# A change to a kernel

A Trainium2 kernel in Tile. Each change is traced through the code before it is run; then its result is given, and at the end why.

## The inputs

From the reference program:

~~~python
D_MODEL = 1024
BATCH = 1
SEQ = 256
DEPTH = 2
N_HEADS_MLA = 8
MLA_QK_NOPE = 64
MLA_QK_ROPE = 32
MLA_V = 64
MLA_Q_RANK = 768
MLA_KV_RANK = 256
MLA_QK = MLA_QK_NOPE + MLA_QK_ROPE
N_HEADS_SB = 8
SB_HEAD = 64
N_HEADS_MOBA = 8
MOBA_HEAD = 64
MOBA_BLOCK = 256
MOBA_TOPK = 3
MOBA_Q_CHUNK = 32
Q_BLOCK = 128
ROPE_THETA = 500000.0
PARTIAL_ROPE_DIM = MOBA_HEAD // 4
D_FF = 4 * D_MODEL
N_BRANCH = 3
EPS = 1e-6
NEG_INF = -1e30
W_MLA = N_HEADS_MLA * MLA_V
W_SB = N_HEADS_SB * SB_HEAD
W_MOBA = N_HEADS_MOBA * MOBA_HEAD
IN_SPLITS = (MLA_Q_RANK, MLA_KV_RANK, MLA_QK_ROPE, 3 * W_SB, 3 * W_MOBA, N_BRANCH * D_MODEL)
D_IN = sum(IN_SPLITS)
SPLIT_POINTS = [int(v) for v in np.cumsum(IN_SPLITS)[:-1]]
kernel_name = "hybrid_mla_stickbreak_moba_adaln"
_drawn_inputs = setup_inputs
def setup_inputs(seed: int = 0) -> dict:
    key = jax.random.key(seed)
    ks = jax.random.split(key, 24)
    f32 = jnp.float32
    def nrm(k, shape, fan_in):
        return jax.random.normal(k, shape, f32) * (fan_in ** -0.5)
    def gain(k, shape):
        return 1.0 + 0.02 * jax.random.normal(k, shape, f32)
    L = DEPTH
    return {
        "x": jax.random.normal(ks[0], (BATCH, SEQ, D_MODEL), f32),
        "c": jax.random.normal(ks[1], (BATCH, D_MODEL), f32),
        "positions": jnp.broadcast_to(jnp.arange(SEQ, dtype=jnp.int32)[None, :], (BATCH, SEQ)),
        "w_ada": nrm(ks[2], (L, D_MODEL, 6 * D_MODEL), D_MODEL),
        "b_ada": 0.02 * jax.random.normal(ks[3], (L, 6 * D_MODEL), f32),
        "norm1_g": gain(ks[4], (L, D_MODEL)),
        "norm2_g": gain(ks[5], (L, D_MODEL)),
        "w_in": nrm(ks[6], (L, D_MODEL, D_IN), D_MODEL),
        "q_norm_g": gain(ks[7], (L, MLA_Q_RANK)),
        "w_uq": nrm(ks[8], (L, MLA_Q_RANK, N_HEADS_MLA * MLA_QK), MLA_Q_RANK),
        "kv_norm_g": gain(ks[9], (L, MLA_KV_RANK)),
        "w_ukv": nrm(ks[10], (L, MLA_KV_RANK, N_HEADS_MLA * (MLA_QK_NOPE + MLA_V)), MLA_KV_RANK),
        "w_o_mla": nrm(ks[11], (L, W_MLA, D_MODEL), W_MLA),
        "w_o_sb": nrm(ks[12], (L, W_SB, D_MODEL), W_SB),
        "w_o_moba": nrm(ks[13], (L, W_MOBA, D_MODEL), W_MOBA),
        "w_out": nrm(ks[14], (L, D_MODEL, D_MODEL), D_MODEL),
        "w_ff1": nrm(ks[15], (L, D_MODEL, D_FF), D_MODEL),
        "w_ff2": nrm(ks[16], (L, D_FF, D_MODEL), D_FF),
        "final_norm_g": gain(ks[17], (D_MODEL,)),
    }
def setup_inputs(seed=0):
    import zlib
    import numpy as np
    out = dict(_drawn_inputs(seed))
    spreads = {}
    factors = {'norm1_g': 5.169, 'norm2_g': 2.8, 'q_norm_g': 8.0, 'kv_norm_g': 8.0, 'final_norm_g': 2.905}
    for name, (base, spread) in spreads.items():
        noise = np.random.default_rng([zlib.crc32(name.encode()), seed]).standard_normal(out[name].shape)
        drawn = base * np.exp(spread * noise) if base else spread * noise
        out[name] = __import__('jax').numpy.asarray(drawn.astype(out[name].dtype))
    for name, factor in factors.items():
        out[name] = (out[name] * factor).astype(out[name].dtype)
    return out
~~~

## The kernel

This version passes the check below.

~~~python
import math
from contextlib import ExitStack
import ml_dtypes
import numpy as np
import concourse.bass as bass
import concourse.tile as tile
from concourse import mybir
from concourse._compat import with_exitstack
F32 = mybir.dt.float32
F32R = mybir.dt.float32r
BF = mybir.dt.bfloat16
I32 = mybir.dt.int32
AF = mybir.ActivationFunctionType
OP = mybir.AluOpType
AX = mybir.AxisListType
L = 2
D = 1024
S = 256
KT = D // 128
EPS = 1e-6
NEG = -1e30
TWO_PI = 2.0 * math.pi
PI_SAFE = 3.1415925
MAGIC = 12582912.0
WS, WB, AHEAD = 3, 3, 2
SW = 4, 4
WARM = 20, 6, 12, 4
@with_exitstack
def trunk(ctx, tc, xT, cT, pos, inv, signs, masks, vecs, gfin, wada, win, wkpe, wuq, wukv, wo, wout, wff1, wff2, out):
    nc = tc.nc
    cpool = ctx.enter_context(tc.tile_pool(name="const", bufs=1))
    wpool = ctx.enter_context(tc.tile_pool(name="w", bufs=1))
    big = ctx.enter_context(tc.tile_pool(name="big", bufs=1))
    work = ctx.enter_context(tc.tile_pool(name="work", bufs=1))
    psum = ctx.enter_context(tc.tile_pool(name="psum", bufs=1, space=bass.MemoryType.PSUM))
    def mmps(name):
        return psum.tile([128, 2, 256], F32, name=name, tag="mm", bufs=3)
    def atps(name):
        return psum.tile([128, 2, 512], F32, name=name, tag="at", bufs=2)
    def msps(name):
        return psum.tile([128, 512], F32, name=name, tag="ms", bufs=1)
    def slot(name, dt=F32, shape=(128, 8, 256)):
        return big.tile(list(shape), dt, name=name, tag="slot", bufs=8)
    def t512(name, dt=F32):
        return work.tile([128, 2, 256], dt, name=name, tag="t512", bufs=4)
    def t768(name, dt=F32):
        return work.tile([128, 2, 384], dt, name=name, tag="t768", bufs=4)
    def t256(name):
        return work.tile([128, 256], F32, name=name, tag="t256", bufs=5)
    invs = cpool.tile([128, 2], F32, name="invs")
    x = cpool.tile([128, KT, S], F32, name="x")
    ct = cpool.tile([128, KT], F32, name="ct")
    cb = cpool.tile([128, D], F32, name="cb")
    vec = cpool.tile([128, L, 72], F32, name="vec")
    gf = cpool.tile([128, KT], F32, name="gf")
    posi = work.tile([128, S], I32, name="posi", tag="t256", bufs=5)
    msk = cpool.tile([128, 3, 128], BF, name="msk")
    ident_b, mask_sm, mask_sb = (msk[:, i, :] for i in range(3))
    csr = cpool.tile([128, 4, 128], F32R, name="csr")
    upper, rot_m, rot_b, neg_ones = (csr[:, i, :] for i in range(4))
    ident = cpool.tile([128, 128], F32, name="ident")
    minus = neg_ones.bitcast(F32)
    nc.sync.dma_start(ct, cT)
    nc.sync.dma_start(ident, signs[:, 3, :])
    def bc(ap):
        return ap[:, None, :].to_broadcast([128, 2, ap.shape[-1]])
    tab = cpool.tile([128, 4, S], F32, name="tab")
    cosm, cosb, sinm, sinb = (tab[:, i, :] for i in range(4))
    def table_angles():
        posf = t256("posf")
        nc.vector.tensor_copy(posf, posi)
        c1 = 6.28125
        c2 = np.array([TWO_PI - c1], np.float32).view(np.uint32)
        c2 = float((c2 & np.uint32(0xFFFFF000)).view(np.float32)[0])
        c3 = TWO_PI - c1 - c2
        ang = t512("ang")
        n = t512("turns")
        for i in range(2):
            nc.vector.tensor_scalar(ang[:, i, :], posf, invs[:, i:i + 1], None, op0=OP.mult)
        nc.vector.tensor_scalar(n, ang, 1.0 / TWO_PI, MAGIC, op0=OP.mult, op1=OP.add)
        nc.vector.tensor_scalar(n, n, MAGIC, None, op0=OP.subtract)
        for f in (c1, c2, c3):
            nc.vector.scalar_tensor_tensor(ang, n, -f, ang, op0=OP.mult, op1=OP.add)
        nc.vector.tensor_scalar(ang, ang, PI_SAFE, -PI_SAFE, op0=OP.min, op1=OP.max)
        return ang
    def tables(ang):
        nc.scalar.activation(tab[:, 0:2, :], ang, AF.Abs)
        nc.scalar.activation(tab[:, 2:4, :], ang, AF.Sin)
        nc.scalar.activation(tab[:, 0:2, :], tab[:, 0:2, :], AF.Sin, scale=-1.0, bias=quarter)
        nc.scalar.preload_act_table_set(joint)
    eps = cpool.tile([128, 1], F32, name="eps")
    nc.vector.memset(eps, EPS)
    quarter = cpool.tile([128, 1], F32, name="quarter")
    nc.vector.memset(quarter, math.pi / 2)
    joint = "natural_log_exp_and_others"
    tc.keep_in_program_order(nc.scalar.preload_act_table_set(joint))
    def sigmoid(dst, src, tmp):
        nc.scalar.activation(tmp, src, AF.Abs)
        nc.scalar.activation(tmp, tmp, AF.Exp, scale=-1.0)
        nc.scalar.activation(tmp, tmp, AF.Ln, bias=1.0)
        nc.vector.scalar_tensor_tensor(tmp, src, 0.0, tmp, op0=OP.min, op1=OP.subtract)
        nc.scalar.activation(dst, tmp, AF.Exp)
    tc.no_sync_barrier()
    class Job:
        def __init__(self, src, f, parts, raw=False):
            self.src, self.f, self.parts, self.raw = src, f, parts, raw
    jobs = []
    side = []
    state = {"dma": 0, "split": 0}
    PIECES = 4
    def fetch(i):
        job = jobs[i]
        job.ws = wpool.tile([128, 2048], F32, name="ws", tag="ws", bufs=WS)
        o = 0
        for src in (job.src if isinstance(job.src, list) else [job.src]):
            n = src.shape[-1]
            nc.sync.dma_start(job.ws[:, o:o + n], src)
            o += n
            yield
    def fetch_to(i):
        while state["dma"] <= min(i, len(jobs) - 1):
            for _ in fetch(state["dma"]):
                pass
            state["dma"] += 1
    def split_piece():
        i, pc = divmod(state["split"], PIECES)
        if i >= len(jobs):
            return
        job = jobs[i]
        if job.raw:
            state["split"] += PIECES
            return
        if pc == 0:
            job.wh = wpool.tile([128, 2048], F32R, name="wh", tag="wh", bufs=WB)
            job.wl = wpool.tile([128, 2048], F32R, name="wl", tag="wl", bufs=WB)
        n = job.f // PIECES
        a = slice(pc * n, pc * n + n)
        nc.scalar.activation(job.wh[:, a], job.ws[:, a], AF.Copy)
        nc.vector.tensor_sub(job.wl[:, a], job.ws[:, a], job.wh[:, a].bitcast(F32))
        state["split"] += 1
    def split_to(i, pc):
        while state["split"] < min(PIECES * i + pc, PIECES * len(jobs)):
            split_piece()
    def pump():
        for g in list(side[:2]):
            if g[1] > 0:
                g[1] -= 1
                continue
            try:
                g[1] = next(g[0])
            except StopIteration:
                side.remove(g)
    def drain():
        while side:
            pump()
    def spawn(g):
        side.append([g, 0])
    def run(i):
        job = jobs[i]
        fetch_to(i + WS - 1)
        n = len(job.parts)
        split_to(i, PIECES)
        for j, part in enumerate(job.parts):
            split_to(i + AHEAD, PIECES * j // n + 1)
            part(*((job.ws,) if job.raw else (job.wh, job.wl)))
            split_to(i + AHEAD, PIECES * (j + 1) // n)
            pump()
    def split(dh, dl, src):
        nc.scalar.activation(dh, src, AF.Copy)
        nc.vector.tensor_sub(dl, src, dh.bitcast(F32))
    mods = [cpool.tile([128, 48], F32, name=f"mod{l}") for l in range(L)]
    def ada(l, b, ws):
        for i in range(2):
            w = ws[:, i * D:i * D + D]
            nc.vector.scalar_tensor_tensor(w, w, 1.0, cb, op0=OP.mult, op1=OP.mult,
                                           accum_out=mods[l][:, 2 * b + i:2 * b + i + 1])
        s = slice(2 * b, 2 * b + 2)
        nc.vector.tensor_add(mods[l][:, s], mods[l][:, s], vec[:, l, s])
    def ada_jobs(l, chunk):
        for b in (2 * chunk, 2 * chunk + 1):
            pending.append(Job(wada[l, b], 2048, [lambda ws, b=b: ada(l, b, ws)], raw=True))
    pending = []
    every = {"n": 0, "k": 2}
    def add_job(job):
        jobs.append(job)
        every["n"] += 1
        if pending and every["n"] % every["k"] == 0:
            jobs.append(pending.pop(0))
    def flush():
        while pending:
            jobs.append(pending.pop(0))
    def col(l, sec, kt):
        return mods[l][:, sec * 8 + kt:sec * 8 + kt + 1]
    class Rms:
        def __init__(self, n):
            self.n, self.i, self.acc, self.late = n, 0, None, []
        def square(self, a, b, keep=False):
            sq = t512("sq")
            nc.scalar.activation(sq[:, 0, :], a, AF.Square)
            nc.scalar.activation(sq[:, 1, :], b, AF.Square)
            if keep:
                sq2 = t256("sqs")
                nc.vector.tensor_add(sq2, sq[:, 0, :], sq[:, 1, :])
                self.late.append(sq2)
            elif self.i == 0:
                self.acc = work.tile([128, S], F32, name="sacc", tag="rr", bufs=2)
                nc.vector.tensor_add(self.acc, sq[:, 0, :], sq[:, 1, :])
            else:
                nc.vector.tensor_add(sq[:, 0, :], sq[:, 0, :], sq[:, 1, :])
                nc.vector.tensor_add(self.acc, self.acc, sq[:, 0, :])
            self.i += 1
        def square_late(self, a):
            sq = t256("sql")
            nc.scalar.activation(sq, a, AF.Square)
            self.late.append(sq)
        def sum(self):
            self.ps = mmps("ssum")[:, 0, :]
            terms = ([self.acc] if self.acc is not None else []) + self.late
            for i, t in enumerate(terms):
                nc.tensor.matmul(self.ps, minus, t, start=i == 0, stop=i == len(terms) - 1)
        def root(self):
            v = t256("v")
            y = t256("y")
            nc.scalar.activation(y, self.ps, AF.Ln, scale=-1.0 / self.n, bias=eps)
            nc.vector.tensor_scalar(v, self.ps, -1.0 / self.n, EPS, op0=OP.mult, op1=OP.add)
            nc.scalar.activation(y, y, AF.Exp, scale=-0.5)
            nc.vector.tensor_mul(v, v, y)
            nc.vector.scalar_tensor_tensor(v, v, -0.5, y, op0=OP.mult, op1=OP.mult)
            r = work.tile([128, S], F32, name="rr", tag="rr", bufs=2)
            nc.vector.scalar_tensor_tensor(r, v, 1.5, y, op0=OP.add, op1=OP.mult)
            return r
    hh = cpool.tile([128, KT, S], F32R, name="hh")
    hl = cpool.tile([128, KT, S], F32R, name="hl")
    def x_pair(u):
        return x[:, 2 * u, :], x[:, 2 * u + 1, :]
    def gain(l, gofs, sc, ks=(0, KT), gs=None):
        if gs is None:
            gs = cpool.tile([128, KT], F32, name=f"gs{l}{sc}")
        a, b = ks
        nc.vector.scalar_tensor_tensor(gs[:, a:b], mods[l][:, sc * 8 + a:sc * 8 + b], 1.0,
                                       vec[:, l, gofs + a:gofs + b], op0=OP.add, op1=OP.mult)
        return gs
    def modulate(l, r, gs, sh, ks=range(KT)):
        ts = {}
        for k in list(ks) + [None]:
            if k is not None:
                ts[k] = t256("ht")
                nc.vector.scalar_tensor_tensor(ts[k], x[:, k, :], gs[:, k:k + 1], r, op0=OP.mult, op1=OP.mult)
                nc.scalar.activation(hh[:, k, :], ts[k], AF.Identity, bias=col(l, sh, k))
            if k is None or k > ks[0]:
                b = ks[-1] if k is None else k - 1
                nc.vector.scalar_tensor_tensor(hl[:, b, :], ts[b], col(l, sh, b), hh[:, b, :].bitcast(F32),
                                               op0=OP.add, op1=OP.subtract)
    def mm3(o, wh, wl, ah, al, first, last):
        nc.tensor.matmul(o, wh, ah, start=first, stop=False)
        nc.tensor.matmul(o, wh, al, start=False, stop=False)
        nc.tensor.matmul(o, wl, ah, start=False, stop=last)
    def half(ps, i, wh, wl, kts, ncol, c, ah, al):
        for k in range(kts):
            c0 = k * ncol + c
            mm3(ps[:, i, :], wh[:, c0:c0 + 128], wl[:, c0:c0 + 128], ah[:, k, :], al[:, k, :],
                k == 0, k == kts - 1)
    def job(src, f, kts, act, done, ncol=256, before=None, outer=False):
        cell = {}
        def part(j, i):
            def go(wh, wl):
                if i == 0:
                    if j == 0 and before:
                        before()
                    cell["ps"] = mmps("ps")
                ah, al = act()
                half(cell["ps"], i, wh, wl, kts, ncol, j * 256 + i * 128, ah, al)
                if i == 1:
                    done(cell["ps"], j)
            return go
        def both(wh, wl):
            ps = mmps("ps")
            ah, al = act()
            for k in range(kts):
                for i in range(2):
                    c = k * ncol + i * 128
                    for n, (w, a) in enumerate(((wh, ah), (wh, al), (wl, ah))):
                        nc.tensor.matmul(ps[:, i, :], w[:, c:c + 128], a[:, k, :],
                                         start=i == 0 and k == 0 and n == 0, stop=k == kts - 1 and n == 2,
                                         skip_group_check=True)
            done(ps, 0)
        if outer:
            add_job(Job(src, f, [both]))
            return
        add_job(Job(src, f, [part(j, i) for j in range(min(ncol, 512) // 256) for i in range(2)]))
    def v_job(src, cell, u, done=None):
        st = {}
        def part(t):
            def go(wh, wl):
                if t == 0:
                    if u == 0:
                        cell["v"] = work.tile([128, 2, 512], F32, name="v", tag="v", bufs=2)
                    st["ps"] = mmps("vps")
                ps = st["ps"]
                for k in range(KT):
                    s = slice(k * 256, k * 256 + 256)
                    mm3(ps[:, t, :], hh[:, k, t * 128:t * 128 + 128], hl[:, k, t * 128:t * 128 + 128],
                        wh[:, s], wl[:, s], k == 0, k == KT - 1)
                if t == 1:
                    nc.scalar.activation(cell["v"][:, :, u * 256:u * 256 + 256], ps, AF.Copy)
                    if done:
                        done()
            return go
        add_job(Job(src, 2048, [part(0), part(1)]))
    def v_part(ps, t, wh, wl, o, ks):
        for k in ks:
            s = slice(o, o + 256)
            o += 256
            for n, (a, w) in enumerate(((hh, wh), (hh, wl), (hl, wh))):
                nc.tensor.matmul(ps[:, t, :], a[:, k, t * 128:t * 128 + 128], w[:, s],
                                 start=t == 0 and k == 0 and n == 0,
                                 stop=k == KT - 1 and n == 2, skip_group_check=True)
    def first_jobs(qk_done, sbv, start):
        banks = {}
        def bank(u):
            if u not in banks:
                if u < 4:
                    t = atps("first")
                    for n in range(2):
                        banks[u + n] = t[:, n, :].rearrange("p (a b) -> p a b", b=256)
                else:
                    banks[u] = mmps("first")
            return banks[u]
        def part(u, i, o, q):
            def go(wh, wl):
                ps = bank(u)
                ks = range(2 * q, 2 * q + 2)
                if u < 4:
                    for k in ks:
                        c = o + (k - 2 * q) * 256 + i * 128
                        for n, (w, a) in enumerate(((wh, hh), (wh, hl), (wl, hh))):
                            nc.tensor.matmul(ps[:, i, :], w[:, c:c + 128], a[:, k, :],
                                             start=i == 0 and k == 0 and n == 0,
                                             stop=k == KT - 1 and n == 2, skip_group_check=True)
                    if q == 3 and i:
                        qk_done(u)(ps, 0)
                else:
                    v_part(ps, i, wh, wl, o, ks)
                    if q == 3 and i:
                        if u == 4:
                            sbv["v"] = work.tile([128, 2, 512], F32, name="v", tag="v", bufs=2)
                        nc.scalar.activation(sbv["v"][:, :, (u - 4) * 256:(u - 3) * 256], ps, AF.Copy)
                        if u == 5:
                            start()
            return go
        for q in range(4):
            for us in (range(4), range(4, 6)):
                jobs.append(Job([win[0, u][:, q * 512:q * 512 + 512] for u in us], 512 * len(us),
                                [part(u, i, 512 * (u - us[0]), q) for u in us for i in range(2)]))
    def av(pT, v, p, oh, ol):
        po = mmps("po")
        for h in range(2):
            d = slice(64 * h, 64 * h + 64)
            vc = slice(p * 128 + 64 * h, p * 128 + 64 * h + 64)
            nc.tensor.matmul(po[d, 0, :], v[:, 0, vc], pT[:, h, 0:256], start=True, stop=False,
                             tile_position=(0, 64 * h))
        for h in range(2):
            d = slice(64 * h, 64 * h + 64)
            vc = slice(p * 128 + 64 * h, p * 128 + 64 * h + 64)
            nc.tensor.matmul(po[d, 0, 128:256], v[:, 1, vc], pT[:, h, 256:384], start=False, stop=True,
                             tile_position=(0, 64 * h))
        split(oh[:, p, :], ol[:, p, :], po[:, 0, :])
    def masked(ps, cols, mask, stop):
        nc.tensor.matmul(ps[:, cols], ident_b, mask, start=False, stop=stop, skip_group_check=True)
    def sb_attn(qk, v, p, out):
        z = atps("z")
        for s in range(2):
            for h in range(2):
                d = slice(64 * h, 64 * h + 64)
                q, k = qk[d, 2 * p, :], qk[d, 2 * p + 1, :]
                if s == 0:
                    nc.tensor.matmul(z[:, h, 0:256], k[:, 0:128], q, start=True, stop=False, skip_group_check=True)
                else:
                    nc.tensor.matmul(z[:, h, 256:384], k[:, 128:256], q[:, 128:256], start=False, stop=False,
                                     skip_group_check=True)
        for h in range(2):
            for c in (0, 256):
                masked(z[:, h, :], slice(c, c + 128), mask_sb, True)
        l = t768("l")
        zv = z[:, :, 0:384]
        nc.scalar.activation(l, zv, AF.Abs)
        nc.scalar.activation(l, l, AF.Exp, scale=-1.0)
        nc.scalar.activation(l, l, AF.Ln, bias=1.0)
        nc.vector.scalar_tensor_tensor(l, zv, 0.0, l, op0=OP.max, op1=OP.add)
        lh, ll = t768("lh", F32R), t768("ll", F32R)
        split(lh, ll, l)
        yield 1
        for h in range(2):
            for o, n, w, c in ((0, 256, upper, 0), (128, 128, neg_ones, 256), (256, 128, upper, 256)):
                for t in (lh, ll):
                    nc.tensor.matmul(z[:, h, o:o + n], w, t[:, h, c:c + n], start=False, stop=t is ll,
                                     skip_group_check=True)
        a = t768("a")
        nc.scalar.activation(a, zv, AF.Exp)
        yield 0
        av(a, v, p, *out)
    def sm_attn(qs, ks, v, p, o, scale):
        s = atps("s")
        for h in range(2):
            nc.tensor.matmul(s[:, h, 0:128], qs[h][:, 0:128], ks[h][:, 0:128], start=True, stop=False,
                             skip_group_check=True)
        for h in range(2):
            nc.tensor.matmul(s[:, h, 128:384], qs[h][:, 128:256], ks[h], start=False, stop=False,
                             skip_group_check=True)
        for h in range(2):
            for c in (0, 256):
                masked(s[:, h, :], slice(c, c + 128), mask_sm, True)
        st = work.tile([128, 12], F32, name="st", tag="st", bufs=4)
        nc.vector.tensor_reduce(st[:, 0:2], s[:, :, 0:128], axis=AX.X, op=OP.max)
        nc.vector.tensor_reduce(st[:, 2:4], s[:, :, 128:384], axis=AX.X, op=OP.max)
        nc.vector.tensor_scalar(st[:, 4:8], st[:, 0:4], -scale, None, op0=OP.mult)
        e = t768("e")
        for i, (a, b) in enumerate(((0, 128), (128, 384))):
            for h in range(2):
                c = 2 * i + h
                nc.scalar.activation(e[:, h, a:b], s[:, h, a:b], AF.Exp, scale=scale,
                                     bias=st[:, 4 + c:5 + c], accum_out=st[:, 8 + c:9 + c])
        yield 0
        nc.vector.reciprocal(st[:, 0:4], st[:, 8:12])
        for i, (a, b) in enumerate(((0, 128), (128, 384))):
            for h in range(2):
                c = 2 * i + h
                nc.vector.tensor_scalar(e[:, h, a:b], e[:, h, a:b], st[:, c:c + 1], None, op0=OP.mult)
        yield 0
        pt = atps("pt")
        for h in range(2):
            nc.tensor.transpose(pt[:, h, 0:128], e[:, h, 0:128], ident)
            nc.tensor.transpose(pt[:, h, 128:256], e[:, h, 128:256], ident)
            nc.tensor.transpose(pt[:, h, 256:384], e[:, h, 256:384], ident)
        pT = t768("pT")
        nc.scalar.activation(pT, pt[:, :, 0:384], AF.Copy)
        yield 0
        av(pT, v, p, *o)
    def otile(name):
        t = slot(name, F32R)
        return t[:, 0:4, :], t[:, 4:8, :]
    def hact():
        return hh, hl
    def rope(ps, dst, n, rot, co, si, t1=None):
        raw, rl = t512("raw", F32R), t512("rl", F32R)
        split(raw[:, :n, :], rl[:, :n, :], ps[:, :n, :])
        if t1 is None:
            t1 = t512("t1")
        nc.vector.tensor_mul(t1[:, :n, :], ps[:, :n, :], co[:, None, :].to_broadcast([128, n, S]))
        yield 0
        rp = mmps("rp")
        nc.tensor.matmul(rp[:, :n, :], rot, raw[:, :n, :], start=True, stop=False)
        nc.tensor.matmul(rp[:, :n, :], rot, rl[:, :n, :], start=False, stop=True)
        t2 = t512("t2")
        nc.vector.tensor_mul(t2[:, :n, :], rp[:, :n, :], si[:, None, :].to_broadcast([128, n, S]))
        dst(t1, t2)
    def seam_warm(n):
        if n:
            ps = mmps("warm").rearrange("p a b -> p (a b)")[:, :384]
        for _ in range(n):
            nc.tensor.matmul(ps, ident_b, msk.rearrange("p a b -> p (a b)"), start=True, stop=True)
    def layer(l):
        T = {}
        mark = len(jobs)
        def sb_done(p):
            def done(ps, j):
                if p == 0:
                    T["sbqk"] = slot("sbqk")
                nc.scalar.activation(T["sbqk"][:, 2 * p, :], ps[:, 0, :], AF.Copy, scale=0.125)
                nc.vector.tensor_copy(T["sbqk"][:, 2 * p + 1, :], ps[:, 1, :])
            return done
        sbv, mbv = {}, {}
        def start_sb():
            T["osb"] = otile("osb")
            for p in range(4):
                spawn(sb_attn(T["sbqk"], sbv["v"], p, T["osb"]))
        if l == 0:
            first_jobs(sb_done, sbv, start_sb)
        else:
            for p in range(4):
                job(win[l, p], 2048, KT, hact, sb_done(p), outer=p == 0)
            v_job(win[l, 4], sbv, 0)
            v_job(win[l, 5], sbv, 1, start_sb)
        def mb_done(p):
            def done(ps, j):
                if p == 0:
                    T["mbqk"] = slot("mbqk")
                def fin(t1, t2):
                    nc.vector.tensor_add(t1, t1, t2)
                side.insert(0, [rope(ps, fin, 2, rot_b, cosb, sinb, T["mbqk"][:, 2 * p:2 * p + 2, :]), 0])
            return done
        for c in range(4, 10) if l == 0 else range(6, 12):
            ada_jobs(l, c)
        for p in range(4):
            job(win[l, 6 + p], 2048, KT, hact, mb_done(p))
        def start_mb():
            T["omb"] = otile("omb")
            for p in range(4):
                qs = [T["mbqk"][64 * h:64 * h + 64, 2 * p, :] for h in range(2)]
                ks = [T["mbqk"][64 * h:64 * h + 64, 2 * p + 1, :] for h in range(2)]
                spawn(sm_attn(qs, ks, mbv["v"], p, T["omb"], 0.125))
        v_job(win[l, 10], mbv, 0)
        v_job(win[l, 11], mbv, 1, start_mb)
        def lat_norm(k0, n, gofs):
            lat, lh, ll = T["lat"], T["lh"], T["ll"]
            q = Rms(n * 128)
            for u in range(n // 2):
                q.square(lat[:, k0 + 2 * u, :], lat[:, k0 + 2 * u + 1, :])
                yield 0
            q.sum()
            r = q.root()
            yield 0
            for k in range(n):
                t = t256("lt")
                nc.vector.scalar_tensor_tensor(t, lat[:, k0 + k, :], vec[:, l, gofs + k:gofs + k + 1], r,
                                               op0=OP.mult, op1=OP.mult)
                split(lh[:, k0 + k, :], ll[:, k0 + k, :], t)
                if k % 2:
                    yield 0
        def lat_done(u):
            def done(ps, j):
                if u == 0:
                    T["lat"] = slot("lat")
                    T["lh"] = slot("lath", F32R)
                    T["ll"] = slot("latl", F32R)
                nc.scalar.activation(T["lat"][:, 2 * u:2 * u + 2, :], ps, AF.Copy)
                if u == 0:
                    side.insert(0, [lat_norm(0, 2, 70), 0])
                if u == 3:
                    side.insert(0, [lat_norm(2, 6, 64), 0])
            return done
        for u in range(4):
            job(win[l, 12 + u], 2048, KT, hact, lat_done(u))
        def gate_done(b, u):
            def done(ps, j):
                if u == 0:
                    T["g", b] = slot("gate")
                g = T["g", b][:, 2 * u:2 * u + 2, :]
                sigmoid(g, ps, g)
            return done
        def gates(b):
            for u in range(4):
                job(win[l, 16 + 4 * b + u], 2048, KT, hact, gate_done(b, u))
        def oproj(b, key, mode):
            def done(u2):
                def d(ps, j):
                    if mode == 0 and u2 == 0 and j == 0:
                        T["m"] = slot("merged")
                    if mode == 2 and u2 == 0 and j == 0:
                        T["mh"], T["ml"] = slot("mh", F32R), slot("ml", F32R)
                    m, g = T["m"], T["g", b]
                    s = slice(4 * u2 + 2 * j, 4 * u2 + 2 * j + 2)
                    if mode == 0:
                        nc.vector.tensor_mul(m[:, s, :], g[:, s, :], ps)
                    else:
                        t = t512("otmp")
                        nc.vector.tensor_mul(t, g[:, s, :], ps)
                        nc.vector.tensor_add(m[:, s, :], m[:, s, :], t)
                    if mode == 2:
                        split(T["mh"][:, s, :], T["ml"][:, s, :], m[:, s, :])
                return d
            for u2 in range(2):
                job(wo[l, b, u2], 2048, 4, lambda: T[key], done(u2), ncol=512,
                    before=(drain if mode == 2 and u2 == 0 else None))
        cell = {}
        def kpe(wh, wl):
            T["km"] = slot("km")
            ps = mmps("kpe")
            half(ps, 0, wh, wl, KT, 128, 0, hh, hl)
            def fin(raw, t2):
                nc.vector.tensor_add(raw[:, 0, :], raw[:, 0, :], t2[:, 0, :])
                nc.vector.tensor_copy(T["km"][64:96, :, :], raw[64:96, 0:1, :].to_broadcast([32, 8, 256]))
            side.insert(0, [rope(ps, fin, 1, rot_m, cosm, sinm), 0])
        add_job(Job(wkpe[l], 1024, [kpe]))
        gates(1)
        nope_done = lambda key: lambda u: lambda ps, j: [
            nc.scalar.activation(T[key][0:64, 4 * (u + j) + 2 * i + h, :], ps[64 * h:64 * h + 64, i, :], AF.Copy)
            for i in range(2) for h in range(2)]
        kv = []
        def ukv(j, i):
            def go(wh, wl):
                if i == 0:
                    cell["kn"] = mmps("kn")
                half(cell["kn"], i, wh, wl, 2, 1024, j * 256 + i * 128, T["lh"], T["ll"])
                if i == 1:
                    nope_done("km")(0)(cell["kn"], j)
            return go
        def mla_v(t):
            def go(wh, wl):
                if t == 0:
                    cell["mv"] = work.tile([128, 2, 512], F32, name="mv", tag="v", bufs=2)
                ps = mmps("mvps")
                for k in range(2):
                    s = slice(k * 1024 + 512, k * 1024 + 1024)
                    mm3(ps, T["lh"][:, k, t * 128:t * 128 + 128], T["ll"][:, k, t * 128:t * 128 + 128],
                        wh[:, s], wl[:, s], k == 0, k == 1)
                nc.scalar.activation(cell["mv"][:, t, :], ps.rearrange("p a b -> p (a b)"), AF.Copy)
            return go
        add_job(Job(wukv[l], 2048, [ukv(0, 0), ukv(0, 1), ukv(1, 0), ukv(1, 1), mla_v(0), mla_v(1)]))
        def qlat():
            return T["lh"][:, 2:8, :], T["ll"][:, 2:8, :]
        def qpe_done(ps, j):
            T["qm"] = slot("qm")
            def fin(raw, t2):
                nc.vector.tensor_add(raw, raw, t2)
                for i in range(2):
                    for h in range(4):
                        nc.vector.tensor_copy(T["qm"][64:96, 4 * i + h, :], raw[32 * h:32 * h + 32, i, :])
            side.insert(0, [rope(ps, fin, 2, rot_m, cosm, sinm), 0])
        def start_mla():
            T["omla"] = otile("omla")
            for p in range(4):
                qs = [T["qm"][0:96, 2 * p + h, :] for h in range(2)]
                ks = [T["km"][0:96, 2 * p + h, :] for h in range(2)]
                spawn(sm_attn(qs, ks, cell["mv"], p, T["omla"], 1.0 / math.sqrt(96.0)))
        def qn_done(u):
            def done(ps, j):
                nope_done("qm")(u)(ps, j)
                if u == 1:
                    start_mla()
            return done
        job(wuq[l, 0], 1536, 6, qlat, qpe_done)
        for u in range(2):
            job(wuq[l, 1 + u], 1536, 6, qlat, qn_done(u))
        oproj(1, "osb", 0)
        gates(2)
        oproj(2, "omb", 1)
        gates(0)
        oproj(0, "omla", 2)
        rms = {}
        def x_one(k, ps, sec):
            nc.vector.scalar_tensor_tensor(x[:, k, :], ps, col(l, sec, k), x[:, k, :], op0=OP.mult, op1=OP.add)
        def final(k, sec):
            if l + 1 < L or sec == 2:
                return
            if k == 0:
                rms["xg"] = slot("xg")
            nc.gpsimd.tensor_scalar(rms["xg"][:, k, :], x[:, k, :], gf[:, k:k + 1], None, op0=OP.mult)
        def x_done(u, ps, sec):
            if u == 0:
                rms["q"] = Rms(D)
            for i in range(2):
                x_one(2 * u + i, ps[:, i, :], sec)
                final(2 * u + i, sec)
            rms["q"].square(*x_pair(u))
        def x_last(i, ps, sec):
            def go():
                x_one(6 + i, ps, sec)
                final(6 + i, sec)
                rms["q"].square_late(x[:, 6 + i, :])
            if i == 0:
                go()
            else:
                rms["last"] = go
        def wout_done(u):
            return lambda ps, j: x_done(u, ps, 2)
        def mact():
            return T["mh"], T["ml"]
        def wout_last(i):
            def go(wh, wl):
                ps = mmps("xl")
                half(ps, 0, wh, wl, KT, 256, i * 128, T["mh"], T["ml"])
                x_last(i, ps[:, 0, :], 2)
            return go
        for u in range(3):
            job(wout[l, u], 2048, KT, mact, wout_done(u))
        add_job(Job(wout[l, 3], 2048, [wout_last(0), wout_last(1)]))
        flush()
        def seam(then):
            def go():
                drain()
                tc.no_sync_barrier()
                with tc.manual_schedule():
                    gs = gain(l, 56, 4) if then == 2 else gain(l + 1, 48, 1) if then == 1 else None
                    rms["last"]()
                    if then:
                        seam_warm(SW[0])
                    rms["q"].sum()
                    if then:
                        seam_warm(SW[1])
                    r = rms["q"].root()
                    if then == 2:
                        modulate(l, r, gs, 3)
                    elif then == 1:
                        modulate(l + 1, r, gs, 0)
                    else:
                        for u in range(4):
                            o = t512("out")
                            nc.vector.tensor_mul(o, rms["xg"][:, 2 * u:2 * u + 2, :], bc(r))
                            nc.sync.dma_start(out[:, 2 * u:2 * u + 2, :], o)
                tc.no_sync_barrier()
            return go
        ff = {}
        def f1_done(g, u):
            def done(ps, j):
                if u == 0:
                    ff["h"], ff["l"] = slot("fh", F32R), slot("fl", F32R)
                r = t512("rl")
                nc.scalar.activation(r, ps, AF.Relu)
                s = slice(2 * u, 2 * u + 2)
                nc.scalar.activation(ff["h"][:, s, :], r, AF.Square)
                nc.vector.tensor_mul(r, r, r)
                nc.vector.tensor_sub(ff["l"][:, s, :], r, ff["h"][:, s, :].bitcast(F32))
            return done
        def f2(g, u, i):
            def go(wh, wl):
                if g == 0 and u == 0 and i == 0:
                    ff["acc"] = [atps(f"ff{n}") for n in range(2)]
                if u == 0 and i == 0:
                    ff["cur"] = ff["nh"], ff["nl"]
                fh, fl = ff["cur"]
                if g == 0 and u == 3 and i == 1:
                    ff["xl"] = msps("xl")[:, 0:256]
                own = u == 3 and i == 1
                o = ff["xl"] if own else ff["acc"][u // 2][:, u % 2, i * 256:i * 256 + 256]
                for k in range(KT):
                    c0 = k * 256 + i * 128
                    st = g == 0 and k == 0 and (i == 0 or own)
                    en = g == 3 and k == KT - 1
                    nc.tensor.matmul(o, wh[:, c0:c0 + 128], fh[:, k, :], start=st, stop=False, skip_group_check=True)
                    nc.tensor.matmul(o, wh[:, c0:c0 + 128], fl[:, k, :], start=False, stop=False,
                                     skip_group_check=True)
                    nc.tensor.matmul(o, wl[:, c0:c0 + 128], fh[:, k, :], start=False, stop=en, skip_group_check=True)
                if g == 3 and u == 3:
                    x_last(i, o, 5)
                elif g == 3 and i == 1:
                    x_done(u, ff["acc"][u // 2][:, u % 2, :].rearrange("p (a b) -> p a b", b=256), 5)
            return go
        def ff1(g):
            for u in range(4):
                job(wff1[l, 4 * g + u], 2048, KT, hact, f1_done(g, u), outer=g == 0 and u == 0)
        def ff2(g):
            for u in (0, 2, 1, 3):
                add_job(Job(wff2[l, 4 * g + u], 2048, [f2(g, u, 0), f2(g, u, 1)]))
        hook(len(jobs), seam(2))
        if l == 0:
            for l2, c in ((0, 10), (0, 11), (1, 0), (1, 1), (1, 2), (1, 3), (1, 4), (1, 5)):
                ada_jobs(l2, c)
        ff1(0)
        def latch():
            ff["nh"], ff["nl"] = ff["h"], ff["l"]
        hook(len(jobs), latch)
        ff1(1)
        ff2(0)
        hook(len(jobs), latch)
        ff1(2)
        ff2(1)
        hook(len(jobs), latch)
        ff1(3)
        ff2(2)
        hook(len(jobs), latch)
        ff2(3)
        flush()
        hook(len(jobs), seam(1 if l + 1 < L else 0))
    hooks = {}
    def hook(i, f):
        hooks.setdefault(i, []).append(f)
    for l in range(L):
        layer(l)
    with tc.manual_schedule():
        wsrc = csr[:, 0:2, :].bitcast(BF).rearrange("p a b -> p (a b)")
        nc.gpsimd.memset(wsrc, 0.0)
        neg = t256("neg")
        nc.gpsimd.memset(neg[:, :128], -1.0)
        nc.gpsimd.tensor_copy(neg_ones, neg[:, :128])
        first_ada = {}
        def ada_fetch(q):
            for b in (4 + q, q):
                t = slot("adaw").rearrange("p a b -> p (a b)")
                nc.sync.dma_start(t, wada[0, b])
                first_ada[b] = t
        for h in range(2):
            nc.sync.dma_start(x[:, 4 * h:4 * h + 4, :], xT[:, 4 * h:4 * h + 4, :])
        ada_fetch(0)
        nc.sync.dma_start(vec, vecs)
        fetch_to(1)
        nc.sync.dma_start(invs, inv)
        nc.sync.dma_start(posi, bass.AP(tensor=pos.tensor, offset=pos.offset, ap=[[0, 128], [1, S]]))
        ada_fetch(1)
        fetch_to(2)
        ada_fetch(2)
        wps = mmps("warm").rearrange("p a b -> p (a b)")
        def warm(n):
            for _ in range(n):
                nc.tensor.matmul(wps, wsrc[:, :128], wsrc, start=True, stop=True)
        warm(WARM[0])
        cd = cpool.tile([128, KT], F32, name="cd")
        nc.scalar.activation(cd, ct, AF.Exp, scale=-1.0)
        nc.vector.tensor_scalar(cd, cd, 1.0, None, op0=OP.add)
        nc.vector.reciprocal(cd, cd)
        nc.vector.tensor_mul(cd, cd, ct)
        diag = work.tile([128, KT, 128], F32, name="diag", tag="v", bufs=2)
        for k in range(KT):
            nc.vector.tensor_scalar(diag[:, k, :], ident, cd[:, k:k + 1], -1.0, op0=OP.mult, op1=OP.mult)
        cps = atps("cps")
        for h in range(2):
            nc.tensor.matmul(cps[:, h, :], minus, diag[:, 4 * h:4 * h + 4, :], start=True, stop=True)
        warm(WARM[1])
        rq = Rms(D)
        for u in range(4):
            rq.square(*x_pair(u), keep=True)
            if u in (0, 1):
                nc.scalar.activation(cb[:, 512 * u:512 * u + 512], cps[:, u, :], AF.Copy)
        rq.sum()
        warm(WARM[2])
        ada(0, 4, first_ada[4])
        r = rq.root()
        ada(0, 0, first_ada[0])
        nc.gpsimd.dma_start(csr[:, 0:3, :], signs[:, 0:3, :])
        def start_job(i):
            split_to(i, PIECES)
            for part in jobs[i].parts:
                part(jobs[i].wh, jobs[i].wl)
        gs0 = gain(0, 48, 1, (0, 2))
        for q in range(4):
            if q:
                ada(0, 4 + q, first_ada[4 + q])
                ada(0, q, first_ada[q])
                gain(0, 48, 1, (2 * q, 2 * q + 2), gs0)
            if q < 3:
                split_to(2 * q, 1)
            modulate(0, r, gs0, 0, range(2 * q, 2 * q + 2))
            if q < 3:
                start_job(2 * q)
                start_job(2 * q + 1)
                fetch_to(2 * q + 4)
                if q == 0:
                    ada_fetch(3)
                    nc.sync.dma_start(msk, masks)
                    nc.sync.dma_start(gf, gfin)
                    ang = table_angles()
                if q == 1:
                    tables(ang)
    tc.no_sync_barrier()
    for i in range(6, len(jobs)):
        for f in hooks.get(i, []):
            f()
        run(i)
    for f in hooks.get(len(jobs), []):
        f()
def constants():
    f = np.float32
    sg = np.zeros((128, 4, 128), f)
    mk = np.zeros((128, 3, 128), f)
    p = np.arange(128)
    q, k = p[:, None], p[None, :]
    sg[:, 0] = np.where(q >= k, -1.0, 0.0)
    for i, group, half in ((1, 32, 16), (2, 64, 8)):
        for g0 in range(0, 128, group):
            for j in range(half):
                sg[g0 + half + j, i, g0 + j] = -1.0
                sg[g0 + j, i, g0 + half + j] = 1.0
    sg[:, 3] = np.eye(128, dtype=f)
    mk[:, 0] = np.eye(128, dtype=f)
    mk[:, 1] = np.where(k <= q, 0.0, NEG)
    mk[:, 2] = np.where(q < k, 0.0, NEG)
    theta = f(500000.0)
    inv_m = theta ** (-np.arange(0, 32, 2, dtype=f) / f(32))
    inv_b = theta ** (-np.arange(0, 16, 2, dtype=f) / f(16))
    inv = np.stack([inv_m[p % 16], np.where(p % 64 < 16, inv_b[p % 8], f(0))], axis=1)
    return np.ascontiguousarray(inv, dtype=f), sg, mk.astype(ml_dtypes.bfloat16)
def pack(w, cols, kt=None):
    k, n = w.shape[-2:]
    w = w.reshape(w.shape[:-2] + (k // 128, 128, n // cols, cols))
    ax = list(range(w.ndim - 4))
    b = w.ndim - 4
    w = w.transpose(ax + [b + 2, b + 1, b, b + 3])
    return np.ascontiguousarray(w.reshape(w.shape[:-2] + (-1,)))
def columns(v):
    v = v.reshape(v.shape[:-1] + (-1, 128))
    return np.swapaxes(v, -1, -2)
def layout(i):
    a = {k: np.asarray(v) for k, v in i.items()}
    d = {}
    d["xT"] = np.ascontiguousarray(a["x"][0].T.reshape(KT, 128, S).transpose(1, 0, 2))
    d["cT"] = np.ascontiguousarray(columns(a["c"][0]))
    d["pos"] = np.ascontiguousarray(a["positions"])
    d["inv"], d["signs"], d["masks"] = constants()
    vec = np.concatenate([columns(a[n]) for n in ("b_ada", "norm1_g", "norm2_g", "q_norm_g", "kv_norm_g")], axis=-1)
    d["vecs"] = np.ascontiguousarray(vec.transpose(1, 0, 2))
    d["gfin"] = np.ascontiguousarray(columns(a["final_norm_g"]))
    w = a["w_ada"].reshape(L, D, 24, 2, 128).transpose(0, 2, 4, 3, 1)
    d["wada"] = np.ascontiguousarray(w.reshape(L, 24, 128, 2048))
    w = a["w_in"]
    ql, ckv, kpe, sb, mb, gt = np.split(w, [768, 1024, 1056, 2592, 4128], axis=-1)
    def heads(t):
        q, k, v = np.split(t, 3, axis=-1)
        qk = np.stack([q.reshape(L, D, 4, 128), k.reshape(L, D, 4, 128)], axis=3).reshape(L, D, 1024)
        return np.concatenate([qk, v], axis=-1)
    d["win"] = pack(np.concatenate([heads(sb), heads(mb), ckv, ql, gt], axis=-1), 256)
    d["wkpe"] = pack(np.concatenate([kpe] * 4, axis=-1), 128)[:, 0]
    uq = a["w_uq"].reshape(L, 768, 8, 96)
    d["wuq"] = pack(np.concatenate([uq[..., 64:].reshape(L, 768, 256), uq[..., :64].reshape(L, 768, 512)],
                                   axis=-1), 256)
    ukv = a["w_ukv"].reshape(L, 256, 8, 128)
    d["wukv"] = pack(np.concatenate([ukv[..., :64].reshape(L, 256, 512), ukv[..., 64:].reshape(L, 256, 512)],
                                    axis=-1), 1024)[:, 0]
    d["wo"] = pack(np.stack([a["w_o_mla"], a["w_o_sb"], a["w_o_moba"]], axis=1), 512)
    d["wout"] = pack(a["w_out"], 256)
    d["wff1"] = pack(a["w_ff1"], 256)
    w = a["w_ff2"].reshape(L, 4, 1024, 1024)
    d["wff2"] = np.ascontiguousarray(pack(w, 256).reshape(L, 16, 128, 2048))
    return d
NAMES = ["xT", "cT", "pos", "inv", "signs", "masks", "vecs", "gfin", "wada", "win", "wkpe", "wuq", "wukv", "wo", "wout",
         "wff1", "wff2"]
def kernel(**inputs):
    import concourse.bacc as bacc
    from concourse.bass_utils import run_bass_kernel_spmd
    d = layout(inputs)
    nc = bacc.Bacc("TRN2", target_bir_lowering=False, num_devices=1)
    args = [nc.dram_tensor(n, d[n].shape, mybir.dt.from_np(d[n].dtype), kind="ExternalInput").ap() for n in NAMES]
    o = nc.dram_tensor("outT", (128, KT, S), F32, kind="ExternalOutput").ap()
    with tile.TileContext(nc) as tc:
        trunk(tc, *args, o)
    r = run_bass_kernel_spmd(nc, [{n: d[n] for n in NAMES}], core_ids=[0])
    y = np.asarray(r.results[0]["outT"])
    return np.ascontiguousarray(y.transpose(1, 0, 2).reshape(D, S).T)[None]
~~~

## The check

Each version is built for the chip and then run in the instruction-level simulator with its race detector on. The run must end, and the outputs must be finite and agree with the reference within bounds. A version can fail by a data race, a semaphore race, a deadlock, NaN or inf, wrong values, a read of memory that it has not written, or a refusal by the build. The simulator fills memory that was never written with NaN and refuses most reads of bytes that still belong to an earlier tile. Tile gives a tile its slot at its first write; tiles of one tag take their slots in the order in which the code first writes them, while other ready work may be reordered; a deadlock over slots is found when the kernel is built.

## Change 1, to the kernel above

~~~diff
--- before.py
+++ after.py
@@ -24,7 +24,7 @@
 MAGIC = 12582912.0
 WS, WB, AHEAD = 3, 3, 2
 SW = 4, 4
-WARM = 20, 6, 12, 4
+WARM = 8, 4, 24
 @with_exitstack
 def trunk(ctx, tc, xT, cT, pos, inv, signs, masks, vecs, gfin, wada, win, wkpe, wuq, wukv, wo, wout, wff1, wff2, out):
     nc = tc.nc
@@ -68,20 +68,22 @@
     cosm, cosb, sinm, sinb = (tab[:, i, :] for i in range(4))
     def table_angles():
         posf = t256("posf")
-        nc.vector.tensor_copy(posf, posi)
+        eng = nc.gpsimd
+        angs = [t768("angs").rearrange("p a b -> p (a b)")[:, :512].rearrange("p (a b) -> p a b", b=S) for _ in range(3)]
+        eng.tensor_copy(posf, posi)
         c1 = 6.28125
         c2 = np.array([TWO_PI - c1], np.float32).view(np.uint32)
         c2 = float((c2 & np.uint32(0xFFFFF000)).view(np.float32)[0])
         c3 = TWO_PI - c1 - c2
-        ang = t512("ang")
-        n = t512("turns")
+        ang, n, t = angs
         for i in range(2):
-            nc.vector.tensor_scalar(ang[:, i, :], posf, invs[:, i:i + 1], None, op0=OP.mult)
-        nc.vector.tensor_scalar(n, ang, 1.0 / TWO_PI, MAGIC, op0=OP.mult, op1=OP.add)
-        nc.vector.tensor_scalar(n, n, MAGIC, None, op0=OP.subtract)
+            eng.tensor_scalar(ang[:, i, :], posf, invs[:, i:i + 1], None, op0=OP.mult)
+        eng.tensor_scalar(n, ang, 1.0 / TWO_PI, MAGIC, op0=OP.mult, op1=OP.add)
+        eng.tensor_scalar(n, n, MAGIC, None, op0=OP.subtract)
         for f in (c1, c2, c3):
-            nc.vector.scalar_tensor_tensor(ang, n, -f, ang, op0=OP.mult, op1=OP.add)
-        nc.vector.tensor_scalar(ang, ang, PI_SAFE, -PI_SAFE, op0=OP.min, op1=OP.max)
+            eng.tensor_scalar(t, n, f, None, op0=OP.mult)
+            eng.tensor_sub(ang, ang, t)
+        eng.tensor_scalar(ang, ang, PI_SAFE, -PI_SAFE, op0=OP.min, op1=OP.max)
         return ang
     def tables(ang):
         nc.scalar.activation(tab[:, 0:2, :], ang, AF.Abs)
@@ -199,9 +201,7 @@
             nc.scalar.activation(sq[:, 0, :], a, AF.Square)
             nc.scalar.activation(sq[:, 1, :], b, AF.Square)
             if keep:
-                sq2 = t256("sqs")
-                nc.vector.tensor_add(sq2, sq[:, 0, :], sq[:, 1, :])
-                self.late.append(sq2)
+                self.late += [sq[:, 0, :], sq[:, 1, :]]
             elif self.i == 0:
                 self.acc = work.tile([128, S], F32, name="sacc", tag="rr", bufs=2)
                 nc.vector.tensor_add(self.acc, sq[:, 0, :], sq[:, 1, :])
@@ -776,6 +776,7 @@
         fetch_to(1)
         nc.sync.dma_start(invs, inv)
         nc.sync.dma_start(posi, bass.AP(tensor=pos.tensor, offset=pos.offset, ap=[[0, 128], [1, S]]))
+        ang = table_angles()
         ada_fetch(1)
         fetch_to(2)
         ada_fetch(2)
@@ -828,8 +829,7 @@
                     ada_fetch(3)
                     nc.sync.dma_start(msk, masks)
                     nc.sync.dma_start(gf, gfin)
-                    ang = table_angles()
-                if q == 1:
+                if q == 2:
                     tables(ang)
     tc.no_sync_barrier()
     for i in range(6, len(jobs)):
~~~

### Trace

1. The hunks, in order.
- H1: `WARM = 8, 4, 24`; trip counts of `warm`, which writes `wps` (tag "mm", 3 slots).
- H2: `table_angles` moves from VectorE to GpSimd; `ang`, `n`, `t` become three [128,2,256] views of "t768" tiles (4 slots) in place of two "t512" tiles; the reduction step becomes `tensor_scalar` plus `tensor_sub`.
- H3: `Rms.square(keep=True)` drops the add into a "t256" tile and keeps both halves of the "t512" tile `sq` in `self.late`.
- H4: `ang = table_angles()` is called directly after the `posi` DMA.
- H5: the old call at q == 0 goes; `tables(ang)` moves from q == 1 to q == 2.

2. H1 indices. The uses are `WARM[0]`, `WARM[1]`, `WARM[2]`; no `WARM[3]` appears. Each warm matmul has `start=True, stop=True` on `wps`, which nothing reads. Three entries suffice.

3. H1, "mm" slots. `wps` takes slot one, `rq.sum()` takes a second for `ssum`. `warm(WARM[2])` is the last access of `wps`, before `start_job` asks for `mmps("first")` at u = 4 and u = 5. Counts change, the number of live tiles does not.

4. H2 shapes. A t768 tile is [128,2,384] fp32, 768 elements. `rearrange("p a b -> p (a b)")[:, :512]` then `b=S` yields [128,2,256], elements 0..511 of the row, contiguous. `tables` reads `ang` against `tab[:, 0:2, :]`, also [128,2,256]. Shapes agree.

5. H2 legality. `posi`, `posf`, `invs`, `ang`, `n`, `t` all lie in SBUF, so the rule that GpSimd cannot touch PSUM is met. `tensor_copy(posf, posi)` converts int32 0..255 to fp32 exactly. The pointer scalar `invs[:, i:i + 1]` is [128,1] fp32, the form of `nc.gpsimd.tensor_scalar(rms["xg"]..., gf[:, k:k + 1], None, op0=OP.mult)`. The two-op forms use mult/add and min/max with immediates. `scalar_tensor_tensor` is no longer issued here. Whether the builder accepts every op pair on GpSimd, the Trainium skill does not say; this stays a residual risk.

6. H2, consecutive Pool instructions. The Trainium skill, "GPSIMD Engine Reference", warns that consecutive Pool instructions are no barrier between cores when one reads partitions another core wrote. Every instruction here is elementwise with input and output on the same partitions, so core k reads only what it wrote. The hazard condition is not met.

7. H2 writers before readers. `invs` and `posi` are loaded by the two `dma_start` lines directly above the new call. `ang[:, 0, :]` and `ang[:, 1, :]` are both written in the `for i` loop before `n` reads `ang`. `n` is written whole, `t` is written whole on each trip before `tensor_sub`. Elements 512..767 of each tile are never written and never addressed. No NaN source.

8. H2 arithmetic. Before: (n·(−f)) + ang in fp32. After: t = n·f, ang − t. Negation is exact, so the roundings match. The largest angle is 255·1.0, so n ≤ 41. c1 = 6.28125 = 201/32 gives an exact product; c2 keeps 12 significant bits, times a 6-bit n is exact too. The rounding by `MAGIC`: n is stored as fp32 after the add, then `MAGIC` is subtracted in a separate instruction, so the rounding to an integer takes place. The clamp to ±PI_SAFE stays. Values agree with the old path.

9. "t768" slots. Three of four are taken. Other users are `sb_attn` and `sm_attn`. `start_sb` runs at `u == 5`, `q == 3`, which is job 7 (jobs are q = 0: 0,1; q = 1: 2,3; q = 2: 4,5; q = 3: 6,7). The preamble runs jobs 0..5 only. `n` and `t` end with the GpSimd chain; `ang` ends at `tables(ang)` at q == 2, which precedes job 7. The attention tiles find their slots free.

10. H3, "t512" count. Is four enough? In the preamble, `for u in range(4): rq.square(..., keep=True)` allocates `sq` for u = 0, 1, 2, 3: slots 1, 2, 3, 4, all live until `rq.sum()`. Is any other t512 tile written before the sum? The old `ang` and `turns` are gone from this tag, and `sigmoid`, `rope`, `oproj` come later. The fourth `sq` gets the fourth slot with no wait on a release. The next t512 writer comes after the sum's matmuls in code order, so no cycle forms.

11. H3, the sum. `self.acc` is None, so `terms` has 8 entries. `matmul(self.ps, minus, t, start=i == 0, stop=i == len(terms) - 1)`: i = 0 starts, i = 3 accumulates, i = 7 stops. Each `t` is `sq[:, j, :]`, [128,256] fp32 in SBUF, written by `activation(..., AF.Square)`. The output is 256 columns of one bank. The first-matmul flag clears the bank's bits once, per the Trainium skill, "PSUM — Partial Sum Buffer"; the warm matmuls target another tile and come before and after. The total is −Σx² over 8×128 = 1024 features, matching `Rms(D)`. `keep=True` is used nowhere else.

12. "t256" slots (5). Code order: `neg`, `posi`, `posf`, then `v`, `y` in `root`, then `ht`. `posi` is declared earlier, yet takes its slot at its DMA. `neg` ends at `tensor_copy(neg_ones, ...)`, `posi` at the copy to `posf`, `posf` at the second angle multiply. Peak early count is 3; with `v`, `y` it is at most 5. The four `sqs` tiles are gone and `posi` no longer lives until q == 0, so pressure falls. The releases depend on GpSimd and two DMAs alone.

13. GpSimd queue neighbours. Before the chain: `memset(wsrc)`, `memset(neg)`, `tensor_copy(neg_ones)`. After it: `dma_start(csr[:, 0:3, :], ...)`, which waits for the warm matmuls reading `wsrc`. The chain waits on the `invs` and `posi` DMAs; ahead of them on the sync queue are `ct`, `ident`, `x`, `ada_fetch(0)`, `vec` and `fetch_to(1)` (two of three "ws" slots), none needing a release. The chain waits on nothing later in code, so the queue drains.

14. H5. `tables` at q == 2 sits inside `if q < 3`, so it runs once, with `ang` bound in the enclosing scope. Outside `tables`, `tab` is first read in `rope`, from `mb_done` jobs after job 7. `tables` ends with `preload_act_table_set(joint)`; between q == 1 and q == 2 ScalarE issues only Identity and Copy, so no Exp or Ln meets the Sin set. Removing the old call drops no wait other than its own data edges.

15. Space. No new tag or size: t768, t512 and t256 keep their `bufs`.

16. Weighing. No certain fault was found. The riskiest new access is four `sq` tiles held at once in a four-slot tag, closed by `angs = [t768("angs")...]`, which takes the angle tiles out of "t512", and by `rq.sum()` preceding any further t512 write. A refusal of a GpSimd op form is possible but not shown by the code. The version is expected to pass.

Verdict before the run: it passes the check (chance of passing: 85 in 100).

### Result

The version passed the check.

## Why change 1 passed

A near version read memory that it had not written, or went out of bounds:

~~~text
RuntimeError: Attempt to read data for sbuf tensor posi_76 (id: 12) accessed memory that's uninitialized
~~~

From that version to this one:

~~~diff
--- before.py
+++ after.py
@@ -764,5 +764,4 @@
         nc.gpsimd.memset(neg[:, :128], -1.0)
         nc.gpsimd.tensor_copy(neg_ones, neg[:, :128])
-        ang = table_angles()
         first_ada = {}
         def ada_fetch(q):
@@ -778,4 +777,5 @@
         nc.sync.dma_start(invs, inv)
         nc.sync.dma_start(posi, bass.AP(tensor=pos.tensor, offset=pos.offset, ap=[[0, 128], [1, S]]))
+        ang = table_angles()
         ada_fetch(1)
         fetch_to(2)
~~~

The exposed place is the first instruction of `table_angles`, `eng.tensor_copy(posf, posi)`. The only writer of `posi` is `nc.sync.dma_start(posi, ...)`; the `work.tile(..., name="posi", ...)` call near the top writes nothing. The rule comes from the code and the message: a read must stand after its writer in code order, otherwise Tile has no earlier write to make it wait for.

This version puts `ang = table_angles()` directly below the `invs` and `posi` DMAs, so the GpSimd chain waits for both. In the original kernel the call stood later still, at `q == 0`, which protected the same copy.

The near version differs only in the place of that call: after `nc.gpsimd.tensor_copy(neg_ones, neg[:, :128])`, ahead of both DMAs. The message names `posi_76` as uninitialized. It names no instruction, but the copy is the only reader of `posi`. The multiplies by `invs[:, i:i + 1]` would likewise precede their DMA there (not run, the copy comes first).

The second tight place is the "t512" tag: four `sq` tiles stay live until `rq.sum()` in four slots. `ang` now lives from before them until `tables(ang)` at `q == 2`, and `t768("angs")` keeps it out of that tag. Leaving it in "t512" would likely deadlock the build (not run). The simulator pass settles nothing about the chip.

The trace in hindsight. The forecast was right. Step 7 decided it: `invs` and `posi` "are loaded by the two `dma_start` lines directly above the new call". Step 16 ranked the four `sq` tiles as riskiest and did not name this order, which is what the near version broke.

Two slips, neither affecting the outcome. Step 10 lists "`sigmoid`, `rope`, `oproj`" as later "t512" users; `sigmoid` allocates none, being called as `sigmoid(g, ps, g)`. Step 12 gives the order "`v`, `y` in `root`"; `y` is written first, by `activation(y, self.ps, AF.Ln, ...)`, then `v`.

Step 5 rested on an existing GpSimd call and on unknown builder behaviour. The result settles that doubt: the build accepted these GpSimd forms.

To carry over. When a call is hoisted earlier in a Tile kernel, list every tile it reads and confirm that the DMA or instruction writing each one stands above the new call site; a `tile()` declaration writes nothing. Recount the tag's slots when the hoist lengthens a tile's life.
